# A change to a kernel

A Trainium2 kernel in raw Bass. Each change is traced through the code before it is run; then its result is given, and at the end why.

## The inputs

From the reference program:

~~~python
D_MODEL = 1024
BATCH = 1
SEQ = 256
DEPTH = 2
N_MIXERS = 2
N_CONV_LAYERS = (DEPTH + 1) // 2
N_ATTN_LAYERS = DEPTH // 2
D_FF = 2816
CONV_WIDTH = 31
DIFF_HEAD_DIM = 64
N_DIFF_HEADS = D_MODEL // (2 * DIFF_HEAD_DIM)
Q_BLOCK = 128
EPS = 1e-6
kernel_name = "hybrid_conformer_conv_diff_attn_macaron"
_drawn_inputs = setup_inputs
def setup_inputs(seed: int = 0) -> dict:
    key = jax.random.key(seed)
    ks = jax.random.split(key, 24)
    D, F, W, H, d = D_MODEL, D_FF, CONV_WIDTH, N_DIFF_HEADS, DIFF_HEAD_DIM
    NC, NA = N_CONV_LAYERS, N_ATTN_LAYERS
    nrm = lambda k, shape, s: jax.random.normal(k, shape, jnp.float32) * s
    gain = lambda k, shape: 1.0 + nrm(k, shape, 0.02)
    return {
        "x": nrm(ks[0], (BATCH, SEQ, D), 1.0),
        "ffn_norm": gain(ks[1], (DEPTH, 2, D)),
        "ffn_w_in": nrm(ks[2], (DEPTH, 2, D, 2 * F), D ** -0.5),
        "ffn_w_out": nrm(ks[3], (DEPTH, 2, F, D), F ** -0.5),
        "mix_norm": gain(ks[4], (DEPTH, D)),
        "conv_w_in": nrm(ks[5], (NC, D, 2 * D), D ** -0.5),
        "conv_b_in": nrm(ks[6], (NC, 2 * D), 0.02),
        "conv_dw": nrm(ks[7], (NC, W, D), W ** -0.5),
        "conv_dw_b": nrm(ks[8], (NC, D), 0.02),
        "conv_ln_g": gain(ks[9], (NC, D)),
        "conv_ln_b": nrm(ks[10], (NC, D), 0.02),
        "conv_w_out": nrm(ks[11], (NC, D, D), D ** -0.5),
        "conv_b_out": nrm(ks[12], (NC, D), 0.02),
        "attn_w_qkv": nrm(ks[13], (NA, D, 3 * D), D ** -0.5),
        "attn_q_norm": gain(ks[14], (NA, d)),
        "attn_k_norm": gain(ks[15], (NA, d)),
        "attn_lq1": nrm(ks[16], (NA, d), 0.1),
        "attn_lk1": nrm(ks[17], (NA, d), 0.1),
        "attn_lq2": nrm(ks[18], (NA, d), 0.1),
        "attn_lk2": nrm(ks[19], (NA, d), 0.1),
        "attn_subln_g": gain(ks[20], (NA, 2 * d)),
        "attn_w_out": nrm(ks[21], (NA, D, D), D ** -0.5),
    }
def setup_inputs(seed=0):
    import zlib
    import numpy as np
    out = dict(_drawn_inputs(seed))
    spreads = {}
    factors = {'ffn_norm': 3.373,
     'mix_norm': 2.917,
     'conv_b_in': 3.73,
     'conv_ln_g': 3.484,
     'conv_ln_b': 3.742,
     'attn_q_norm': 7.459,
     'attn_k_norm': 7.827,
     'attn_subln_g': 6.488}
    for name, (base, spread) in spreads.items():
        noise = np.random.default_rng([zlib.crc32(name.encode()), seed]).standard_normal(out[name].shape)
        drawn = base * np.exp(spread * noise) if base else spread * noise
        out[name] = __import__('jax').numpy.asarray(drawn.astype(out[name].dtype))
    for name, factor in factors.items():
        out[name] = (out[name] * factor).astype(out[name].dtype)
    return out
~~~

## The kernel

This version passes the check below. Parts that the changes do not touch are left out, as marked.

~~~python
import math
from contextlib import ExitStack
import numpy as np
import concourse.bass as bass
from concourse import mybir
ALU = mybir.AluOpType
ACT = mybir.ActivationFunctionType
F32 = mybir.dt.float32
F32R = mybir.dt.float32r
AX_X = mybir.AxisListType.X
P = 128
D = 1024
T = 256
TT = T // P
KT = D // P
F = 2816
W = 31
PAD = W - 1
H = 8
DH = 64
EPS = 1e-6
DEPTH = 2
LAMBDA_INIT = 0.8 - 0.6 * math.exp(-0.3 * 1)
FAR = 1e36
CH = 256
FCH = F // CH
BANK = 512
UNIT = 2048
HALF = UNIT // 2
RAW = 3
# ... lines 31 to 36 stand in the diff
UNIT0, CHUNK0, FFN0 = [], [], []
_u = _c = _f = 0
for _kind, _, _, _chunks in STAGES:
    UNIT0.append(_u)
    CHUNK0.append(_c)
    FFN0.append(_f)
    _u += 2 * _chunks + SECOND[_kind]
    _c += _chunks
# ... lines 45 to 51 stand in the diff
def trunk(nc, x, ffn_norm, ffn_w_in, ffn_w_out, mix_norm, conv_w_in, conv_b_in, conv_dw, conv_dw_b,
          conv_ln_g, conv_ln_b, conv_w_out, conv_b_out, attn_w_qkv, attn_q_norm, attn_k_norm,
          attn_lq1, attn_lk1, attn_lq2, attn_lk2, attn_subln_g, attn_w_out, shape_consts, out):
    with ExitStack() as ctx:
        def sb(name, shape, dt=F32):
            return ctx.enter_context(nc.sbuf_tensor(name, shape, dt))
        def sem(name):
            return ctx.enter_context(nc.semaphore(name))
# ... lines 60 to 62 left out
        xs = sb("xs", [P, TT, D])
        xg = sb("xg", [P, TT, D])
        gain = sb("gain", [P, 2, D])
        a_hi = sb("a_hi", [P, KT, T], F32R)
        a_lo = sb("a_lo", [P, KT, T], F32R)
        h_hi = sb("h_hi", [P, 2, 2, T], F32R)
        h_lo = sb("h_lo", [P, 2, 2, T], F32R)
        hs = sb("hs", [P, 2, TT, CH])
        hid, sil = hs[:, 0, :, :], hs[:, 1, :, :]
        junk = sb("junk", [P, 2, BANK], mybir.dt.bfloat16)
        consts = sb("consts", [P, P + 2 * P])
        ident = consts[:, 0:P]
        dist = consts[:, P:3 * P]
        ss = sb("ss", [P, 6, TT, 2])
        rstd = sb("rstd", [P, 6, TT])
        msq = sb("msq", [P, 6, TT])
        exponent = sb("exponent", [P, 8])
        mix = sb("mix", [P, MIX])
        acc = ctx.enter_context(nc.psum_tensor("acc", [P, 4, BANK], F32))
        pg = ctx.enter_context(nc.psum_tensor("pg", [P, 2, BANK], F32))
        pt = ctx.enter_context(nc.psum_tensor("pt", [P, 2, BANK], F32))
# ... lines 84 to 107 stand in the diff
        qT = mix[:, at:at + H * T].rearrange("p (h n) -> p h n", h=H)
        at += H * T
        kT = mix[:, at:at + H * T].rearrange("p (h n) -> p h n", h=H)
# ... lines 111 to 130 left out
        raw_ready = [sem(f"raw_ready{i}") for i in range(RAW)]
        hi_done = sem("hi_done")
        lo_done = sem("lo_done")
# ... lines 134 to 139 stand in the diff
        turned = sem("turned")
        a_hi_done = sem("a_hi_done")
        a_lo_done = sem("a_lo_done")
        ss_done = sem("ss_done")
        mean_done = sem("mean_done")
        power_done = sem("power_done")
# ... lines 146 to 148 left out
        chunk_out = sem("chunk_out")
        hid_turned = sem("hid_turned")
        h_hi_done = sem("h_hi_done")
        h_lo_done = sem("h_lo_done")
# ... lines 153 to 159 stand in the diff
        u_turned = sem("u_turned")
        pad_zero = sem("pad_zero")
# ... lines 162 to 168 stand in the diff
        s_lo_done = sem("s_lo_done")
        at_loaded = sem("at_loaded")
        lam_sum = sem("lam_sum")
# ... lines 172 to 184 left out
        on_done = sem("on_done")
        on_turned = sem("on_turned")
# ... lines 187 to 192 stand in the diff
                return ffn_w_in[layer, which].rearrange("(k p) n -> p k n", p=P), F
            if kind == "conv":
                return conv_w_in[0].rearrange("(k p) n -> p k n", p=P), D
# ... lines 196 to 201 left out
        def _(sp):
# ... lines 203 to 205 left out
            def load_first(s, n, c, part, i=0):
# ... lines 207 to 210 left out
                for g in range(2):
                    if apart is not None:
                        sp.dma_start(dst[:, :, g * CH:(g + 1) * CH],
                                     src[:, rows, bass.ds(c * CH + g * apart, CH)]).then_inc(raw_ready[n % RAW], 16)
# ... lines 215 to 248 left out
            for half in range(2):
                for t in range(TT):
                    sp.wait_ge(x_ready, 4 * 5 + 2 * half + t + 1)
                    sp.dma_start(out[0, t * P:(t + 1) * P, half * BANK:(half + 1) * BANK],
                                 xs[:, t, half * BANK:(half + 1) * BANK]).then_inc(out_stored, 16)
            sp.wait_ge(out_stored, 16 * 4)
# ... lines 255 to 271 stand in the diff
            for n, (kind, a, t) in enumerate(POWERS):
                src, dst = {"turn": lambda: (msq[:, a, :], rstd[:, a, :]), "ln": lambda: (ln_v, ln_r),
                            "qk": lambda: (grp[:, t, :], grr[:, t, :]), "out": lambda: (grp[:, a, :], grr[:, a, :])}[kind]()
                pool.wait_ge(mean_done, n + 1)
                nc.gpsimd.tensor_tensor(dst, src, exponent[:, 0:src.shape[-1]], ALU.pow).then_inc(power_done, 1)
                if kind == "turn" and a < 4:
                    pool.wait_ge(xg_ready, 4 * (a + 1))
                    load_gain(a + 2)
                if kind == "turn" and a == CONV:
# ... lines 281 to 286 stand in the diff
                        for c in range(2):
                            for b, v in enumerate((attn_q_norm, attn_k_norm)):
# ... lines 289 to 291 left out
                    for b, v in enumerate((attn_lq1, attn_lk1, attn_lq2, attn_lk2)):
                        pool.dma_start(lam4[:, b, :], v[0].partition_broadcast(P)).then_inc(at_loaded, 16)
        @block.tensor
        def _(pe):
            def unit_ready(n, i=0):
                pe.wait_ge(lo_done, 2 * (n + 1) + i * 2 * RING)
            def products(dst, stat_hi, stat_lo, moves, first, last, begins, ends=None):
                for j, (m_hi, _) in enumerate(moves):
                    mm = pe.matmul(dst[j], stat_hi, m_hi, start=first, stop=False)
                    if begins and j == 0:
                        mm.then_inc(unit_begun, 1)
# ... lines 303 to 308 left out
            def first_unit(n, part, banks, hooks=(), i=0):
                unit_ready(n, i)
                hi, lo = w_hi[n % RING], w_lo[n % RING]
                for k in range(4):
                    if k < len(hooks) and hooks[k] is not None:
                        hooks[k]()
                    kt = 4 * part + k
                    cols = slice(k * BANK, (k + 1) * BANK)
                    for t in range(TT):
                        tok = slice(t * P, (t + 1) * P)
                        end = kt == KT - 1
                        products([banks[t]], a_hi[:, kt, tok], a_lo[:, kt, tok], [(hi[:, cols], lo[:, cols])],
                                 kt == 0, end, k == 0 and t == 0, chunk_done if end else None)
# ... lines 322 to 342 left out
            def turn(r, half):
                for t in range(TT):
                    pe.wait_ge(xg_ready, 4 * r + 2 * half + t + 1)
                    if half:
                        pe.wait_ge(a_lo_done, 4 * r + t + 1)
                    for k in range(4):
                        mm = pe.transpose(pt[:, t, k * P:(k + 1) * P],
                                          xg[:, t, half * BANK + k * P:half * BANK + (k + 1) * P], ident)
# ... lines 351 to 361 stand in the diff
                        for t in range(TT):
                            mm = pe.transpose(pt[:, 0, (2 * k + t) * P:(2 * k + t + 1) * P],
                                              hid[:, t, k * P:(k + 1) * P], ident)
                    mm.then_inc(hid_turned, 1)
                def hidden_ready(c, i=0):
                    pe.wait_ge(h_lo_done, FCH * f + c + 1 + i * 2)
                def left(slot):
# ... lines 369 to 379 stand in the diff
                    hidden_ready(c - 1, i)
                    second_unit(n + 2, left((c - 1) % 2), first, False, lambda: turn_hidden(c, i), i)
# ... lines 382 to 390 left out
            def conv(s):
                u, c0 = UNIT0[s], CHUNK0[s]
                chunks = STAGES[s][3]
                def turn_u(c):
                    pe.wait_ge(chunk_out, 2 * (c0 + c + 1))
                    if c >= 2:
                        pe.wait_ge(u_placed, c - 1)
                    for k in range(2):
                        for t in range(TT):
                            mm = pe.transpose(pt[:, c % 2, (2 * k + t) * P:(2 * k + t + 1) * P],
                                              hid[:, t, k * P:(k + 1) * P], ident)
                    mm.then_inc(u_turned, 1)
                turn(s, 0)
                a_ready(s, 0)
                for c in range(chunks):
                    banks = [(acc if c % 2 else pg)[:, t, :] for t in range(TT)]
                    if c >= 2:
                        pe.wait_ge(chunk_out, 2 * (c0 + c - 1))
                    mid = (lambda: turn(s, 1)) if c == 0 else (lambda: turn_u(c - 1))
                    first_unit(u + 2 * c, 0, banks, (None, None, mid))
# ... lines 411 to 432 stand in the diff
                    pe.wait_ge(s_lo_done, w + 1)
                    second_unit(u + 2 * chunks + w, a_left(w), w == 0, w == KT // 2 - 1)
            def attn(s):
                u, c0 = UNIT0[s], CHUNK0[s]
                def turn_q(c):
                    for t in range(TT):
# ... lines 439 to 441 left out
                        for k in range(4):
                            mm = pe.transpose(pt[:, t, k * P:(k + 1) * P],
                                              xg[:, 0, t * BANK + k * P:t * BANK + (k + 1) * P], ident)
                        mm.then_inc(q_turned, 1)
# ... lines 446 to 532 left out
        def _(act):
            def round_half(n, half, i=0):
                if half == 0:
                    act.wait_ge(raw_ready[n % RAW], 32 * (n // RAW + 1) + i * (32 * RING // RAW))
                    if n >= RING:
                        act.wait_ge(unit_begun, n - RING + 2 + i * RING)
                cols = slice(half * HALF, (half + 1) * HALF)
                nc.scalar.copy(w_hi[n % RING][:, cols], raw[n % RAW][:, cols]).then_inc(hi_done, 1)
            def tick(n, i=0, mid=None):
                if n + AHEAD < UNITS:
                    round_half(n + AHEAD, 0, i)
                if mid is not None:
                    mid()
                if n + AHEAD < UNITS:
                    round_half(n + AHEAD, 1, i)
            def turn(r, half):
                for t in range(TT):
                    act.wait_ge(turned, 4 * r + 2 * half + t + 1)
                    nc.scalar.copy(a_hi[:, 4 * half:4 * half + 4, t * P:(t + 1) * P],
                                   pt[:, t, :].rearrange("p (k n) -> p k n", k=4)).then_inc(a_hi_done, 1)
                for t in range(TT):
                    if r == 0:
                        act.wait_ge(x_loaded, 32)
                    else:
                        act.wait_ge(x_ready, 4 * (r - 1) + 2 * half + t + 1)
                    if 4 * r + 2 * half + t >= 2:
                        act.wait_ge(ss_done, 4 * r + 2 * half + t - 1)
                    nc.scalar.activation(junk[:, t, :], xs[:, t, half * BANK:(half + 1) * BANK], ACT.Square,
                                         accum_out=ss[:, r, t, half:half + 1]).then_inc(ss_done, 1)
            def ffn(s):
                f, u, c0 = FFN0[s], UNIT0[s], CHUNK0[s]
# ... lines 564 to 577 stand in the diff
                tick(u + 2, 0, lambda: hidden(0))
                def chunk(c, i, skip_first):
# ... lines 580 to 595 left out
            def conv(s):
                u, c0 = UNIT0[s], CHUNK0[s]
# ... lines 598 to 628 stand in the diff
                u, c0 = UNIT0[s], CHUNK0[s]
                def squares(c):
                    for t in range(TT):
                        act.wait_ge(chunk_out, 2 * (c0 + c) + t + 1)
                        nc.scalar.activation(xg[:, 1, t * BANK:(t + 1) * BANK], vv[:, t, 0:BANK],
                                             ACT.Square).then_inc(sq_done, 1)
                def place_q(c):
                    dst, a = (qT, 0) if c % 2 == 0 else (kT, 1)
                    if c == 0:
                        act.wait_ge(at_loaded, 16 * 9)
                    for t in range(TT):
                        act.wait_ge(q_turned, 2 * c + t + 1)
                        nc.scalar.activation(dst[:, 4 * (c // 2):4 * (c // 2) + 4, t * P:(t + 1) * P],
                                             pt[:, t, :].rearrange("p (k n) -> p k n", k=4), ACT.Copy,
                                             scale=gq[:, a:a + 1]).then_inc(q_placed, 1)
# ... lines 644 to 680 left out
                for n in range(H + 1, 2 * H):
                    exps(n)
                    if n == H + 2:
                        act.wait_ge(o_done, H)
                        nc.scalar.activation(xg[:, 1, :], pg[:, :, :].rearrange("p a n -> p (a n)"), ACT.Square).then_inc(osq_done, 1)
# ... lines 686 to 689 left out
                nc.scalar.activation(xg[:, 1, :], pg[:, :, :].rearrange("p a n -> p (a n)"), ACT.Square).then_inc(osq_done, 1)
                tick(u + 12)
                for t in range(TT):
                    for j in range(2):
                        act.wait_ge(on_turned, 2 * t + j + 1)
                        nc.scalar.activation(a_hi[:, 4 * j:4 * j + 4, t * P:(t + 1) * P],
                                             pt[:, j, :].rearrange("p (k n) -> p k n", k=4), ACT.Copy,
# ... lines 697 to 705 stand in the diff
        def _(dve):
            links = [0]
            def link(ins):
                links[0] += 1
                ins.then_inc(step, 1)
                dve.wait_ge(step, links[0])
            def power_ready(*key):
                dve.wait_ge(power_done, POWER_AT[key] + 1)
            def rest_half(n, half, i=0):
                dve.wait_ge(hi_done, 2 * n + half + 1 + i * 2 * RING)
                cols = slice(half * HALF, (half + 1) * HALF)
                nc.vector.tensor_tensor(w_lo[n % RING][:, cols], raw[n % RAW][:, cols],
                                        w_hi[n % RING][:, cols].bitcast(F32), ALU.subtract).then_inc(lo_done, 1)
            def tick(n, i=0, mid=None):
                if n + AHEAD < UNITS:
                    rest_half(n + AHEAD, 0, i)
                if mid is not None:
                    mid()
                if n + AHEAD < UNITS:
                    rest_half(n + AHEAD, 1, i)
            def update(r, half, scale):
                cols = slice(half * BANK, (half + 1) * BANK)
                for t in range(TT):
                    if r:
                        dve.wait_ge(acc_done, 4 * (r - 1) + 2 * half + t + 1)
                        nc.vector.scalar_tensor_tensor(out=xs[:, t, cols], in0=acc[:, 2 * t + half, :], scalar=scale,
                                                       in1=xs[:, t, cols], op0=ALU.mult, op1=ALU.add).then_inc(x_ready, 1)
                    if r < len(STAGES):
                        if r:
# ... lines 735 to 741 stand in the diff
                for t in range(TT):
                    dve.wait_ge(a_hi_done, 4 * r + 2 * half + t + 1)
                    dst = (slice(None), slice(4 * half, 4 * half + 4), slice(t * P, (t + 1) * P))
                    nc.vector.tensor_tensor(a_lo[dst], pt[:, t, :].rearrange("p (k n) -> p k n", k=4),
                                            a_hi[dst].bitcast(F32), ALU.subtract).then_inc(a_lo_done, 1)
            def token_factors(r):
                dve.wait_ge(ss_done, 4 * (r + 1))
                link(nc.vector.tensor_tensor(msq[:, r, :], ss[:, r, :, 0], ss[:, r, :, 1], ALU.add))
# ... lines 750 to 755 stand in the diff
                turn_rest(s, 1)
                token_factors(s)
            def ffn(s):
                f, u, c0 = FFN0[s], UNIT0[s], CHUNK0[s]
# ... lines 760 to 766 stand in the diff
                    dve.wait_ge(h_hi_done, FCH * f + c + 1 + i * 2)
                    nc.vector.tensor_tensor(h_lo[:, c % 2, :, :].rearrange("p k n -> p (k n)"), pt[:, 0, :],
                                            h_hi[:, c % 2, :, :].rearrange("p k n -> p (k n)").bitcast(F32),
                                            ALU.subtract).then_inc(h_lo_done, 1)
# ... lines 771 to 791 left out
            def conv(s):
                u, c0 = UNIT0[s], CHUNK0[s]
                chunks = STAGES[s][3]
                def glu(c):
# ... lines 796 to 854 stand in the diff
                u, c0 = UNIT0[s], CHUNK0[s]
                def lambdas():
                    dve.wait_ge(at_loaded, 16 * 9)
                    for a in range(2):
                        link(nc.vector.tensor_tensor(lprod, lam4[:, 2 * a, :], lam4[:, 2 * a + 1, :], ALU.mult))
                        mm = nc.vector.reduce_sum(lsum[:, a:a + 1], lprod, AX_X)
                        if a == 0:
                            link(mm)
                    mm.then_inc(lam_sum, 1)
                def take(c):
                    src = [(acc[:, 2 + t, :] if c % 2 else pg[:, t, :]) for t in range(TT)]
                    for t in range(TT):
                        dve.wait_ge(chunk_done, 2 * (c0 + c) + t + 1)
                        cols = slice(0, BANK) if c < 4 else slice((c - 4) * BANK, (c - 3) * BANK)
                        nc.vector.tensor_scalar(vv[:, t, cols], src[t], rstd[:, s, t:t + 1], None,
                                                ALU.mult).then_inc(chunk_out, 1)
# ... lines 871 to 951 left out
                for t in range(TT):
                    for j in range(2):
                        dve.wait_ge(o_hi_done, 2 * t + j + 1)
                        dst = (slice(None), slice(4 * j, 4 * j + 4), slice(t * P, (t + 1) * P))
                        nc.vector.scalar_tensor_tensor(out=a_lo[dst], in0=pt[:, j, :].rearrange("p (k n) -> p k n", k=4),
                                                       scalar=gs, in1=a_hi[dst].bitcast(F32), op0=ALU.mult,
# ... lines 958 to 966 stand in the diff
            update(len(STAGES), 0, 0.5)
            update(len(STAGES), 1, 0.5)
# ... lines 969 to 981 left out
    consts = np.concatenate([np.eye(P), np.where(away < 0, FAR, away)], axis=1).astype(np.float32)
# ... lines 983 to 987 left out
~~~

## The check

Each version is built for the chip and then run in the instruction-level simulator with its race detector on. The run must end, and the outputs must be finite and agree with the reference within bounds. A version can fail by a data race, a semaphore race, a deadlock, NaN or inf, wrong values, a read of memory that it has not written, or a refusal by the build. The simulator fills memory that was never written with NaN and refuses most reads of bytes that still belong to an earlier tile.

## Change 1, to the kernel above

~~~diff
--- before.py
+++ after.py
@@ -31,6 +31,11 @@
 RING = 6
 AHEAD = 4
 MIX = 7600
+VK = 4
+PK = KT - VK
+DIAGS = 3
+ROWS = W + 3
+HEAD, STEP, TAIL = 3, DIAGS, 1
 STAGES = [("ffn", 0, 0, FCH), ("conv", 0, 0, 2 * D // BANK), ("ffn", 0, 1, FCH),
           ("ffn", 1, 0, FCH), ("attn", 1, 0, 3 * D // BANK), ("ffn", 1, 1, FCH)]
 SECOND = {"ffn": FCH, "conv": KT // 2, "attn": KT // 2}
@@ -45,7 +50,7 @@
     _f += _kind == "ffn"
 UNITS = _u
 CONV, ATTN = 1, 4
-POWERS = [("turn", 0, 0), ("turn", 1, 0), ("ln", 0, 0), ("ln", 1, 0), ("turn", 2, 0), ("turn", 3, 0), ("turn", 4, 0)] \
+POWERS = [("turn", 0, 0), ("turn", 1, 0), ("ln", 0, 0), ("turn", 2, 0), ("turn", 3, 0), ("turn", 4, 0)] \
     + [("qk", c, t) for c in range(4) for t in range(TT)] + [("out", 0, 0), ("out", 1, 0), ("turn", 5, 0)]
 POWER_AT = {key: n for n, key in enumerate(POWERS)}
 QK_CHUNKS = [0, 2, 1, 3, 4, 5]
@@ -84,24 +89,29 @@
         at = 0
         ab = mix[:, at:at + TT * BANK].rearrange("p (t n) -> p t n", t=TT)
         at += TT * BANK
-        sg = mix[:, at:at + TT * CH].rearrange("p (t n) -> p t n", t=TT)
-        at += TT * CH
-        up = mix[:, at:at + KT * (PAD + T)].rearrange("p (k n) -> p k n", k=KT)
-        at += KT * (PAD + T)
+        sg = sil
+        up = mix[:, at:at + VK * (PAD + T)].rearrange("p (k n) -> p k n", k=VK)
+        at += VK * (PAD + T)
         cv = mix[:, at:at + KT * T].rearrange("p (k n) -> p k n", k=KT)
         at += KT * T
-        taps = mix[:, at:at + KT * W].rearrange("p (k w) -> p k w", k=KT)
-        at += KT * W
-        chan = mix[:, at:at + 3 * KT].rearrange("p (a k) -> p a k", a=3)
-        at += 3 * KT
+        rows = cv[:].rearrange("p k n -> p (k n)")[0:ROWS, 0:D]
+        chan = mix[:, at:at + KT * ROWS].rearrange("p (k w) -> p k w", k=KT)
+        at += KT * ROWS
+        tap_hi = mix[:, at:at + PK * W].rearrange("p (k w) -> p k w", k=PK).bitcast(F32R)
+        at += PK * W
+        tap_lo = mix[:, at:at + PK * W].rearrange("p (k w) -> p k w", k=PK)
+        at += PK * W
         b_out = mix[:, at:at + D]
         at += D
-        bn = mix[:, at:at + 12].rearrange("p (a s) -> p a s", a=2)
-        at += 12
-        mv = mix[:, at:at + 2]
-        at += 2
-        ln_v, ln_r = mix[:, at:at + 1], mix[:, at + 1:at + 2]
-        at += 2
+        bn = mix[:, at:at + 24].rearrange("p (t a s) -> p t a s", t=TT, a=2)
+        at += 24
+        mv = mix[:, at:at + 4].rearrange("p (t a) -> p t a", t=TT)
+        at += 4
+        ln_v, ln_r, ln_b = mix[:, at:at + 2], mix[:, at + 2:at + 4], mix[:, at + 4:at + 5]
+        at += 5
+        in_h = [h[:].rearrange("p a k n -> p (a k n)") for h in (h_hi, h_lo)]
+        diag_hi, diag_lo = (h[:, 0:DIAGS * P].rearrange("p (s n) -> p s n", n=P) for h in in_h)
+        up_hi, up_lo = (h[:, DIAGS * P:DIAGS * P + 2 * (PAD + T)].rearrange("p (k n) -> p k n", k=2) for h in in_h)
         assert at <= MIX
         b_in = xg
         at = 0
@@ -134,6 +144,7 @@
         unit_begun = sem("unit_begun")
         x_loaded = sem("x_loaded")
         consts_loaded = sem("consts_loaded")
+        gain0_loaded = sem("gain0_loaded")
         gain_loaded = [sem("gain_loaded0"), sem("gain_loaded1")]
         x_ready = sem("x_ready")
         xg_ready = sem("xg_ready")
@@ -153,7 +164,16 @@
         acc_done = sem("acc_done")
         out_stored = sem("out_stored")
         step = sem("step")
-        cv_loaded = sem("cv_loaded")
+        rows_loaded = sem("rows_loaded")
+        rows_turned = sem("rows_turned")
+        chan_set = sem("chan_set")
+        tap_lo_set = sem("tap_lo_set")
+        b_out_loaded = sem("b_out_loaded")
+        up_lo_set = sem("up_lo_set")
+        diag_hi_set = sem("diag_hi_set")
+        diag_lo_set = sem("diag_lo_set")
+        diag_used = sem("diag_used")
+        cv_taken = sem("cv_taken")
         bin_loaded = sem("bin_loaded")
         sig_done = sem("sig_done")
         ab_done = sem("ab_done")
@@ -162,7 +182,8 @@
         u_placed = sem("u_placed")
         tap_done = sem("tap_done")
         c_turned = sem("c_turned")
-        ln_done = sem("ln_done")
+        ln_b_set = sem("ln_b_set")
+        ln_done = [sem(f"ln_done{t}") for t in range(TT)]
         n_turned = sem("n_turned")
         act_done = sem("act_done")
         s_hi_done = sem("s_hi_done")
@@ -187,6 +208,19 @@
         o_hi_done = sem("o_hi_done")
         o_lo_done = sem("o_lo_done")
         block = ctx.enter_context(nc.Block())
+        def over_taps(engine, pair, do, after_head=None):
+            def at_tap(j, i):
+                for b in range(2):
+                    do(2 * (pair * W + j) + b, 2 * pair + b, j if type(i) is int else i * STEP + j, i)
+            for j in range(HEAD):
+                at_tap(j, 0)
+            if after_head is not None:
+                after_head()
+            with engine.Fori(0, (W - HEAD - TAIL) // STEP) as i:
+                for j in range(HEAD, HEAD + STEP):
+                    at_tap(j, i)
+            for j in range(W - TAIL, W):
+                at_tap(j, 0)
         def w_in_source(s):
             kind, layer, which, _ = STAGES[s]
             if kind == "ffn":
@@ -255,17 +289,13 @@
         @block.gpsimd
         def _(pool):
             gains = [ffn_norm[0, 0], mix_norm[0], ffn_norm[0, 1], ffn_norm[1, 0], mix_norm[1], ffn_norm[1, 1]]
-            pool.dma_start(consts[:, :], shape_consts).then_inc(consts_loaded, 16)
             def load_gain(n):
                 pool.dma_start(gain[:, n % 2, :], gains[n].partition_broadcast(P)).then_inc(gain_loaded[n % 2], 16)
-            load_gain(0)
             load_gain(1)
-            with nc.allow_non_contiguous_dma(reason="per-channel vectors, once"):
-                for k in range(KT):
-                    pool.dma_start(taps[:, k, :], conv_dw[0, :, k * P:(k + 1) * P].rearrange("w p -> p w")).then_inc(cv_loaded, 16)
-                for a, v in enumerate((conv_dw_b, conv_ln_g, conv_ln_b)):
-                    pool.dma_start(chan[:, a, :], v[0].rearrange("(k p) -> p k", p=P)).then_inc(cv_loaded, 16)
-            pool.dma_start(b_out, conv_b_out[0].partition_broadcast(P)).then_inc(cv_loaded, 16)
+            pool.dma_start(rows[0:W, :], conv_dw[0]).then_inc(rows_loaded, 16)
+            for a, v in enumerate((conv_dw_b, conv_ln_g, conv_ln_b)):
+                pool.dma_start(rows[W + a:W + a + 1, :], v).then_inc(rows_loaded, 16)
+            pool.dma_start(b_out, conv_b_out[0].partition_broadcast(P)).then_inc(b_out_loaded, 16)
             nc.gpsimd.memset(up[:, :, 0:PAD], 0.0).then_inc(pad_zero, 1)
             nc.gpsimd.memset(exponent[:, :], -0.5).then_inc(exponent_set, 1)
             pool.wait_ge(exponent_set, 1)
@@ -281,6 +311,19 @@
                     pool.wait_ge(turned, 4 * (CONV + 1))
                     pool.dma_start(b_in[:].rearrange("p t n -> p (t n)"),
                                    conv_b_in[0].partition_broadcast(P)).then_inc(bin_loaded, 16)
+                    pool.wait_ge(tap_lo_set, 1)
+                    def lower(d, k, tap, i):
+                        if d >= DIAGS:
+                            pool.wait_ge(diag_used, d - DIAGS + 1 + i * 2 * STEP)
+                        nc.gpsimd.tensor_tensor(diag_lo[:, d % DIAGS, :], ident,
+                                                tap_lo[:, k, bass.ds(tap, 1)].to_broadcast([P, P]),
+                                                ALU.mult).then_inc(diag_lo_set, 1)
+                    pool.wait_ge(acc_done, 4 * CONV)
+                    pool.wait_ge(pad_zero, 1)
+                    for padded in (up_hi, up_lo):
+                        nc.gpsimd.tensor_copy(padded[:, :, 0:PAD], up[:, 0:2, 0:PAD]).then_inc(pad_zero, 1)
+                    for pair in range(PK // 2):
+                        over_taps(pool, pair, lower)
                 if kind == "turn" and a == CONV + 1:
                     pool.wait_ge(x_ready, 4 * (CONV + 1))
                     with nc.allow_non_contiguous_dma(reason="per-feature vectors, once"):
@@ -351,11 +394,15 @@
                     mm.then_inc(turned, 1)
             def a_ready(r, half):
                 pe.wait_ge(a_lo_done, 4 * r + 2 * half + 2)
+            def turn_rows():
+                pe.wait_ge(rows_loaded, 16 * 4)
+                for k in range(KT):
+                    mm = pe.transpose(acc[:, 3, k * ROWS:(k + 1) * ROWS], rows[:, k * P:(k + 1) * P], ident[0:ROWS, 0:ROWS])
+                mm.then_inc(rows_turned, 1)
             def ffn(s):
                 f, u, c0 = FFN0[s], UNIT0[s], CHUNK0[s]
                 banks = [pg[:, t, :] for t in range(TT)]
-                def banks_free(c, i=0):
-                    pe.wait_ge(chunk_out, 2 * (c0 + c) + i * 4)
+                banks0 = [acc[:, 2 * t, :] for t in range(TT)]
                 def turn_hidden(c, i=0):
                     pe.wait_ge(chunk_out, 2 * (c0 + c + 1) + i * 4)
                     for k in range(2):
@@ -369,11 +416,12 @@
                     return lambda k: (h_hi[:, slot, k, :], h_lo[:, slot, k, :])
                 turn(s, 0)
                 a_ready(s, 0)
-                first_unit(u, 0, banks, (None, None, lambda: turn(s, 1)))
+                first_unit(u, 0, banks0, (None, None, lambda: turn(s, 1)))
                 a_ready(s, 1)
-                first_unit(u + 1, 1, banks)
+                first_unit(u + 1, 1, banks0, (turn_rows,) if s == 0 else ())
                 def chunk(c, b, i, first):
-                    banks_free(c, i)
+                    if c > 1:
+                        pe.wait_ge(chunk_out, 2 * (c0 + c) + i * 4)
                     n = u + 2 + 3 * (c - 1)
                     first_unit(n, 0, banks, (None, None, lambda: turn_hidden(c - 1, 0)) if first else (), i)
                     first_unit(n + 1, 1, banks, (), i)
@@ -411,22 +459,38 @@
                     if c == 0:
                         a_ready(s, 1)
                     first_unit(u + 2 * c + 1, 1, banks)
-                turn_u(chunks - 1)
-                for t in range(TT):
-                    for k in range(KT):
-                        if t == 0:
-                            pe.wait_ge(tap_done, 2 * W * (k // 2 + 1))
-                        mm = pe.transpose(acc[:, 2 * t + k // 4, (k % 4) * P:(k % 4 + 1) * P],
-                                          cv[:, k, t * P:(t + 1) * P], ident)
-                    mm.then_inc(c_turned, 1)
-                pe.wait_ge(u_placed, chunks)
+                for pair in range(PK // 2):
+                    first = chunks - PK // 2 + pair
+                    if pair:
+                        pe.wait_ge(u_placed, first + 1)
+                    pe.wait_ge(up_lo_set, pair + 1)
+                    pe.wait_ge(pad_zero, 3)
+                    def shifted(d, k, tap, i):
+                        pe.wait_ge(diag_hi_set, d + 1 + i * 2 * STEP)
+                        pe.wait_ge(diag_lo_set, d + 1 + i * 2 * STEP)
+                        dst = acc[:, 2 - 2 * pair + k % 2, 0:T]
+                        d_hi, d_lo = diag_hi[:, d % DIAGS, :], diag_lo[:, d % DIAGS, :]
+                        u_hi, u_lo = up_hi[:, k % 2, bass.ds(tap, T)], up_lo[:, k % 2, bass.ds(tap, T)]
+                        begins, ends = d % (2 * W) < 2, d % (2 * W) >= 2 * W - 2
+                        pe.matmul(dst, d_hi, u_hi, start=begins, stop=False)
+                        pe.matmul(dst, d_hi, u_lo, start=False, stop=False)
+                        pe.matmul(dst, d_lo, u_hi, start=False, stop=ends).then_inc(diag_used, 1)
+                    over_taps(pe, pair, shifted, (lambda: turn_u(chunks - 1)) if pair == 0 else None)
+                for a, k0 in ((1, 4), (0, 0)):
+                    for t, banks in enumerate((pg, pt)):
+                        for k in range(k0, k0 + 4):
+                            if t == 0 and k % 2 == 0:
+                                if k < VK:
+                                    pe.wait_ge(tap_done, W * (k + 2))
+                                else:
+                                    pe.wait_ge(cv_taken, k - VK + 2)
+                            mm = pe.transpose(banks[:, a, (k % 4) * P:(k % 4 + 1) * P], cv[:, k, t * P:(t + 1) * P], ident)
+                        mm.then_inc(c_turned, 1)
                 for j in range(KT // 2):
-                    if j >= 2:
-                        pe.wait_ge(act_done, j - 1)
                     for t in range(TT):
-                        pe.wait_ge(ln_done, t + 1)
+                        pe.wait_ge(ln_done[t], 1)
                         for k in range(2):
-                            mm = pe.transpose(pt[:, j % 2, k * T + t * P:k * T + (t + 1) * P],
+                            mm = pe.transpose((pg if j < 2 else pt)[:, j % 2, k * T + t * P:k * T + (t + 1) * P],
                                               xg[:, t, (2 * j + k) * P:(2 * j + k + 1) * P], ident)
                     mm.then_inc(n_turned, 1)
                 for w in range(KT // 2):
@@ -564,14 +628,31 @@
                 def gate(c, i=0):
                     for t in range(TT):
                         act.wait_ge(chunk_done, 2 * (c0 + c) + t + 1 + i * 4)
-                        nc.scalar.activation(sil[:, t, :], pg[:, t, 0:CH], ACT.Silu,
+                        src = pg[:, t, 0:CH] if c else acc[:, 2 * t, 0:CH]
+                        nc.scalar.activation(sil[:, t, :], src, ACT.Silu,
                                              scale=rstd[:, s, t:t + 1]).then_inc(silu_done, 1)
                 def hidden(c, i=0):
                     act.wait_ge(hid_turned, FCH * f + c + 1 + i * 2)
                     nc.scalar.copy(h_hi[:, c % 2, :, :].rearrange("p k n -> p (k n)"), pt[:, 0, :]).then_inc(h_hi_done, 1)
-                turn(s, 0)
-                tick(u)
-                turn(s, 1)
+                if s == 0:
+                    round_half(0, 0)
+                    round_half(0, 1)
+                    turn(s, 0)
+                    round_half(1, 0)
+                    round_half(1, 1)
+                    turn(s, 1)
+                    for n in range(2, AHEAD):
+                        round_half(n, 0)
+                        round_half(n, 1)
+                    tick(u)
+                    act.wait_ge(rows_turned, 1)
+                    nc.scalar.copy(chan[:].rearrange("p k w -> p (k w)"), acc[:, 3, 0:KT * ROWS]).then_inc(chan_set, 1)
+                    act.wait_ge(chan_set, 1)
+                    nc.scalar.copy(tap_hi, chan[:, VK:KT, 0:W]).then_inc(chan_set, 1)
+                else:
+                    turn(s, 0)
+                    tick(u)
+                    turn(s, 1)
                 tick(u + 1)
                 act.wait_ge(power_done, POWER_AT["turn", s, 0] + 1)
                 gate(0)
@@ -598,31 +679,50 @@
                 chunks = STAGES[s][3]
                 def place(c):
                     act.wait_ge(u_turned, c + 1)
-                    nc.scalar.copy(up[:, 2 * c:2 * c + 2, PAD:PAD + T],
+                    dst = up[:, 2 * c:2 * c + 2, :] if 2 * c < VK else up_hi
+                    if 2 * c > VK:
+                        act.wait_ge(diag_used, W * (2 * c - VK))
+                    nc.scalar.copy(dst[:, :, PAD:PAD + T],
                                    pt[:, c % 2, :].rearrange("p (k n) -> p k n", k=2)).then_inc(u_placed, 1)
+                def upper(d, k, tap, i):
+                    if d >= DIAGS:
+                        act.wait_ge(diag_used, d - DIAGS + 1 + i * 2 * STEP)
+                    nc.scalar.activation(diag_hi[:, d % DIAGS, :], ident, ACT.Copy,
+                                         scale=tap_hi[:, k, bass.ds(tap, 1)].bitcast(F32)).then_inc(diag_hi_set, 1)
+                def take(pair):
+                    act.wait_ge(diag_used, 2 * W * (pair + 1))
+                    for b in range(2):
+                        k = VK + 2 * pair + b
+                        nc.scalar.activation(cv[:, k, :], acc[:, 2 - 2 * pair + b, 0:T], ACT.Identity,
+                                             bias=chan[:, k, W:W + 1]).then_inc(cv_taken, 1)
                 turn(s, 0)
                 tick(u)
                 turn(s, 1)
                 for c in range(chunks):
                     if c:
-                        tick(u + 2 * c)
+                        tick(u + 2 * c, 0, lambda: place(c - 1))
                     tick(u + 2 * c + 1)
                     for t in range(TT):
                         act.wait_ge(ab_done, 2 * c + t + 1)
                         nc.scalar.activation(sg[:, t, :], ab[:, t, CH:2 * CH], ACT.Sigmoid).then_inc(sig_done, 1)
-                    if c:
-                        place(c - 1)
+                over_taps(act, 0, upper)
                 place(chunks - 1)
-                tick(u + 2 * chunks)
+                over_taps(act, 1, upper, lambda: take(0))
+                take(1)
+                act.wait_ge(power_done, POWER_AT["ln", 0, 0] + 1)
+                act.wait_ge(ln_b_set, 1)
+                nc.scalar.activation(xg[:, 1, :], pt[:, :, :].rearrange("p a n -> p (a n)"), ACT.Identity,
+                                     bias=ln_b, scale=ln_r[:, 1:2]).then_inc(ln_done[1], 1)
                 for j in range(KT // 2):
                     act.wait_ge(n_turned, j + 1)
                     for k in range(2):
                         kt = 2 * j + k
-                        mm = nc.scalar.activation(cv[:, kt, :], pt[:, j % 2, k * T:(k + 1) * T], ACT.Silu,
-                                                  bias=chan[:, 2, kt:kt + 1], scale=chan[:, 1, kt:kt + 1])
+                        mm = nc.scalar.activation(cv[:, kt, :], (pg if j < 2 else pt)[:, j % 2, k * T:(k + 1) * T], ACT.Silu,
+                                                  bias=chan[:, kt, W + 2:W + 3], scale=chan[:, kt, W + 1:W + 2])
                     mm.then_inc(act_done, 1)
                     act.wait_ge(act_done, j + 1)
                     nc.scalar.copy(a_hi[:, 2 * j:2 * j + 2, :], cv[:, 2 * j:2 * j + 2, :]).then_inc(s_hi_done, 1)
+                tick(u + 2 * chunks)
                 for w in range(1, 4):
                     tick(u + 2 * chunks + w)
             def attn(s):
@@ -697,9 +797,8 @@
                                              scale=gs).then_inc(o_hi_done, 1)
                 for w in range(1, 4):
                     tick(u + 12 + w)
-            for n in range(AHEAD):
-                round_half(n, 0)
-                round_half(n, 1)
+            act.dma_start(gain[:, 0, :], ffn_norm[0, 0].partition_broadcast(P)).then_inc(gain0_loaded, 16)
+            act.dma_start(consts[:, :], shape_consts).then_inc(consts_loaded, 16)
             for s, (kind, _, _, _) in enumerate(STAGES):
                 {"ffn": ffn, "conv": conv, "attn": attn}[kind](s)
         @block.vector
@@ -735,7 +834,10 @@
                             dve.wait_ge(x_ready, 4 * (r - 1) + 2 * half + t + 1)
                         else:
                             dve.wait_ge(x_loaded, 32)
-                        dve.wait_ge(gain_loaded[r % 2], 16 * (r // 2 + 1))
+                        if r:
+                            dve.wait_ge(gain_loaded[r % 2], 16 * ((r + 1) // 2))
+                        else:
+                            dve.wait_ge(gain0_loaded, 16)
                         nc.vector.tensor_tensor(xg[:, t, cols], xs[:, t, cols], gain[:, r % 2, cols],
                                                 ALU.mult).then_inc(xg_ready, 1)
             def turn_rest(r, half):
@@ -750,6 +852,22 @@
                 nc.vector.tensor_scalar(msq[:, r, :], msq[:, r, :], 1.0 / D, EPS, ALU.mult, ALU.add).then_inc(mean_done, 1)
             def enter(s, scale):
                 update(s, 0, scale)
+                if s == 0:
+                    update(s, 1, scale)
+                    rest_half(0, 0)
+                    rest_half(0, 1)
+                    turn_rest(s, 0)
+                    rest_half(1, 0)
+                    rest_half(1, 1)
+                    turn_rest(s, 1)
+                    token_factors(s)
+                    for n in range(2, AHEAD):
+                        rest_half(n, 0)
+                        rest_half(n, 1)
+                    tick(UNIT0[s])
+                    dve.wait_ge(chan_set, 2)
+                    nc.vector.tensor_tensor(tap_lo, chan[:, VK:KT, 0:W], tap_hi.bitcast(F32), ALU.subtract).then_inc(tap_lo_set, 1)
+                    return
                 turn_rest(s, 0)
                 tick(UNIT0[s])
                 update(s, 1, scale)
@@ -760,7 +878,8 @@
                 def gated(c, i=0):
                     for t in range(TT):
                         dve.wait_ge(silu_done, 2 * (FCH * f + c) + t + 1 + i * 4)
-                        nc.vector.scalar_tensor_tensor(out=hid[:, t, :], in0=pg[:, t, CH:2 * CH],
+                        src = pg[:, t, CH:2 * CH] if c else acc[:, 2 * t, CH:2 * CH]
+                        nc.vector.scalar_tensor_tensor(out=hid[:, t, :], in0=src,
                                                        scalar=rstd[:, s, t:t + 1], in1=sil[:, t, :],
                                                        op0=ALU.mult, op1=ALU.mult).then_inc(chunk_out, 1)
                 def hidden(c, i=0):
@@ -796,59 +915,76 @@
                     src = acc if c % 2 else pg
                     for t in range(TT):
                         dve.wait_ge(chunk_done, 2 * (c0 + c) + t + 1)
-                        for g in range(2):
-                            mm = nc.vector.scalar_tensor_tensor(
-                                out=ab[:, t, g * CH:(g + 1) * CH], in0=src[:, t, g * CH:(g + 1) * CH],
-                                scalar=rstd[:, s, t:t + 1],
-                                in1=b_in[:].rearrange("p t n -> p (t n)")[:, g * D + c * CH:g * D + (c + 1) * CH],
-                                op0=ALU.mult, op1=ALU.add)
-                        mm.then_inc(ab_done, 1)
+                        nc.vector.scalar_tensor_tensor(
+                            out=ab[:, t, :].rearrange("p (g n) -> p g n", g=2),
+                            in0=src[:, t, :].rearrange("p (g n) -> p g n", g=2),
+                            scalar=rstd[:, s, t:t + 1], in1=b_in[:, :, c * CH:(c + 1) * CH],
+                            op0=ALU.mult, op1=ALU.add).then_inc(ab_done, 1)
                     for t in range(TT):
                         dve.wait_ge(sig_done, 2 * c + t + 1)
                         nc.vector.tensor_tensor(hid[:, t, :], ab[:, t, 0:CH], sg[:, t, :], ALU.mult).then_inc(chunk_out, 1)
-                def convolve(c):
+                def first_tap(c):
                     dve.wait_ge(u_placed, c + 1)
                     for k in (2 * c, 2 * c + 1):
-                        nc.vector.tensor_scalar(cv[:, k, :], up[:, k, 0:T], taps[:, k, 0:1], chan[:, 0, k:k + 1],
+                        nc.vector.tensor_scalar(cv[:, k, :], up[:, k, 0:T], chan[:, k, 0:1], chan[:, k, W:W + 1],
                                                 ALU.mult, ALU.add).then_inc(tap_done, 1)
-                    base = 2 * W * c
-                    with dve.Fori(0, PAD // 2) as i:
-                        for j in (1, 2):
+                def more_taps(c, start, stop):
+                    with dve.Fori(0, (stop - start) // 2) as i:
+                        for j in (start, start + 1):
                             for b, k in enumerate((2 * c, 2 * c + 1)):
-                                dve.wait_ge(tap_done, base + 2 * (j - 1) + b + 1 + i * 4)
+                                dve.wait_ge(tap_done, 2 * (W * c + j - 1) + b + 1 + i * 4)
                                 nc.vector.scalar_tensor_tensor(
                                     out=cv[:, k, :], in0=up[:, k, bass.ds(i * 2 + j, T)],
-                                    scalar=taps[:, k, bass.ds(i * 2 + j, 1)], in1=cv[:, k, :],
+                                    scalar=chan[:, k, bass.ds(i * 2 + j, 1)], in1=cv[:, k, :],
                                     op0=ALU.mult, op1=ALU.add).then_inc(tap_done, 1)
-                    dve.wait_ge(tap_done, base + 2 * W)
-                dve.wait_ge(cv_loaded, 16 * (KT + 4))
+                def lower_input(c):
+                    dve.wait_ge(u_placed, c + 1)
+                    nc.vector.tensor_tensor(up_lo[:, :, PAD:PAD + T], pt[:, c % 2, :].rearrange("p (k n) -> p k n", k=2),
+                                            up_hi[:, :, PAD:PAD + T].bitcast(F32), ALU.subtract).then_inc(up_lo_set, 1)
                 dve.wait_ge(bin_loaded, 16)
                 dve.wait_ge(pad_zero, 1)
                 power_ready("turn", s, 0)
-                for c in range(chunks):
-                    if c:
-                        tick(u + 2 * c)
-                    tick(u + 2 * c + 1)
-                    glu(c)
-                    if c:
-                        convolve(c - 1)
-                tick(u + 2 * chunks)
-                convolve(chunks - 1)
-                for t in range(TT):
-                    nc.vector.tensor_tensor(xs[:, t, :], xs[:, t, :], b_out, ALU.add)
-                for t in range(TT):
-                    dve.wait_ge(c_turned, t + 1)
-                    for a in range(2):
-                        link(nc.vector.bn_stats(bn[:, a, :], acc[:, 2 * t + a, :]))
-                    link(nc.vector.bn_aggr(mv, bn))
-                    nc.vector.tensor_scalar(ln_v, mv[:, 1:2], EPS, None, ALU.add).then_inc(mean_done, 1)
-                    power_ready("ln", t, 0)
-                    nc.vector.tensor_scalar(xg[:, t, :], acc[:, 2 * t:2 * t + 2, :].rearrange("p a n -> p (a n)"),
-                                            mv[:, 0:1], ln_r, ALU.subtract, ALU.mult).then_inc(ln_done, 1)
+                tick(u + 1)
+                glu(0)
+                tick(u + 2)
+                tick(u + 3)
+                glu(1)
+                first_tap(0)
+                more_taps(0, 1, 5)
+                tick(u + 4)
+                tick(u + 5)
+                glu(2)
+                more_taps(0, 5, 9)
+                tick(u + 6)
+                lower_input(2)
+                tick(u + 7)
+                glu(3)
+                more_taps(0, 9, W)
+                first_tap(1)
+                more_taps(1, 1, 3)
+                lower_input(3)
+                more_taps(1, 3, W)
+                for a in (1, 0):
+                    for t, banks in enumerate((pg, pt)):
+                        dve.wait_ge(c_turned, (2 - 2 * a) + t + 1)
+                        mm = nc.vector.bn_stats(bn[:, t, a, :], banks[:, a, :])
+                        if a == 0:
+                            link(mm)
+                            link(nc.vector.bn_aggr(mv[:, t, :], bn[:, t, :, :]))
+                nc.vector.tensor_scalar(ln_v, mv[:, :, 1], EPS, None, ALU.add).then_inc(mean_done, 1)
+                power_ready("ln", 0, 0)
+                nc.vector.scalar_tensor_tensor(out=ln_b, in0=mv[:, 1, 0:1], scalar=-1.0, in1=ln_r[:, 1:2],
+                                               op0=ALU.mult, op1=ALU.mult).then_inc(ln_b_set, 1)
+                nc.vector.tensor_scalar(xg[:, 0, :], pg[:, :, :].rearrange("p a n -> p (a n)"),
+                                        mv[:, 0, 0:1], ln_r[:, 0:1], ALU.subtract, ALU.mult).then_inc(ln_done[0], 1)
                 for j in range(KT // 2):
                     dve.wait_ge(s_hi_done, j + 1)
                     nc.vector.tensor_tensor(a_lo[:, 2 * j:2 * j + 2, :], cv[:, 2 * j:2 * j + 2, :],
                                             a_hi[:, 2 * j:2 * j + 2, :].bitcast(F32), ALU.subtract).then_inc(s_lo_done, 1)
+                dve.wait_ge(b_out_loaded, 16)
+                tick(u + 2 * chunks)
+                for t in range(TT):
+                    nc.vector.tensor_tensor(xs[:, t, :], xs[:, t, :], b_out, ALU.add)
                 for w in range(1, 4):
                     tick(u + 2 * chunks + w)
             def attn(s):
@@ -958,9 +1094,6 @@
                                                        op1=ALU.subtract).then_inc(o_lo_done, 1)
                 for w in range(1, 4):
                     tick(u + 12 + w)
-            for n in range(AHEAD):
-                rest_half(n, 0)
-                rest_half(n, 1)
             for s, (kind, _, _, _) in enumerate(STAGES):
                 enter(s, 0.5 if s and STAGES[s - 1][0] == "ffn" else 1.0)
                 {"ffn": ffn, "conv": conv, "attn": attn}[kind](s)
~~~

### Trace

1. Inventory, in diff order.
- Constants VK=4, PK=4, DIAGS=3, ROWS=34, HEAD/STEP/TAIL=3/3/1. POWERS loses one "ln".
- `mix` is re-laid: `sg` becomes `sil`, `up` has 4 rows, and `rows` aliases `cv`. `chan`, `tap_hi`, `tap_lo`, `bn`, `mv`, `ln_*` are new or resized. The diag and padded buffers alias `h_hi`/`h_lo`.
- New semaphores; `ln_done` becomes a list; `over_taps` is added.
- Pool: gain 0 and consts DMAs move to ACT. Row DMAs, pad copies and `lower` are added.
- PE: `turn_rows` into acc bank 3; ffn chunk 0 into acc banks 0 and 2; the wait before chunk 1 goes. Diagonal matmuls use acc 2,3 then 0,1; LN transposes go to pg/pt.
- ACT: stage 0 order, chan/tap copies, `place`, `upper`, `take`, half of LN, a later tick.
- DVE: gain waits, stage 0 entry, gated source, fused glu, split taps, `lower_input`, LN, and the b_out add moved, with `tick(u + 2 * chunks)`, behind LN.

2. Space in `mix`: ab 1024, up 4*286 = 1144 (2168), cv 2048 (4216), chan 272 (4488), taps 248 (4736), b_out 1024 (5760), then 33, giving 5793 <= 7600. Each `h` holds 1024 per partition; diag 384 + padded 572 = 956 fits.

3. `over_taps`: head j = 0..2, Fori of (31-3-1)/3 = 9 trips with j = 3..5, tail j = 30. Trip 0 has taps 3-5, trip 4 has 15-17, trip 8 has 27-29. Each trip adds 6 diagonals and 6 % 3 = 0, so the static slot holds. The tail has d = 60,61; pair 1 starts at d = 62, slot 2, following d = 61 in slot 1. The slot wait `d - DIAGS + 1 + i * 2 * STEP` frees exactly the previous holder. Start is set on d%62 < 2, one per bank, and stop on 60,61. Banks 2,3 then 0,1 keep the groups apart.

4. Can the diagonal loop deadlock? After six diagonals PE runs `turn_u(3)`, which needs glu(3). That needs the c=3 sigmoids, which ACT issues before `over_taps(act, 0, upper)`. DVE `lower_input(2)` needs place(2), inside ACT's tick(u+6), after turn_u(2), which needs glu(2); DVE issued glu(2) earlier. Pool reaches its loop after tap_lo_set 1 and acc_done 4, both from earlier work. Pair 1 needs place(3), which needs diag_used 62. No cycle.

5. Are `up_hi`/`up_lo` overwritten early? place(3) waits diag_used 31*2 = 62, all of pair 0. `lower_input(3)` waits u_placed 4, behind it. The pads carry pad_zero 2 and 3, and PE waits for 3. The old h readers finished before acc_done 4.

6. Weight startup: DVE rests units 0, 1, 2, 3, then 4, in ACT's order. PE's first unit waits lo_done 2. `turn_rows` sits in unit 1 and ACT waits for it only after tick(u), so DVE's tick(0) has its hi_done 10. Later second units write acc bank 3 only after h_lo_done, behind ACT's chan copy. Row loads need 64 and receive 64. The columns 31, 32, 33 are bias, LN gain, LN bias, matching `W`, `W + 1`, `W + 2`.

7. ffn chunk 0 in acc 0,2: update half 0 reads banks 0 and 2 before xg_ready, for which `turn(s, 0)` waits. Half 1 reads 1 and 3. Chunk 1's pg was last read in the preceding stage, and no chunk 0 uses it. Gain counts for r = 1..5 are 16, 16, 32, 32, 48, matching the loads.

8. Tap counts on DVE: trips 2, 2, 11 for c=0 cover taps 1..30; for c=1, 1 and 14 trips. Waits begin at 2*31*c+1+b and advance 4 per trip. PE wants 62 and 124, the totals reached. cv_taken thresholds 2 and 4 match.

9. LayerNorm: c_turned runs a=1 (1,2), a=0 (3,4), matching `(2 - 2 * a) + t + 1`. The unlinked bn_stats of a=1 precede a linked one, so in-order completion covers them. POWERS and mean_done stay aligned with one two-column "ln". ACT reads pt while DVE reads pg, and both stat reads are finished. PE writes pg after ln_done[0] and pt (j=2) after ln_done[1], so the dropped act_done wait is not needed with four banks.

10. The moved xs add: `nc.vector.tensor_tensor(xs[:, t, :], xs[:, t, :], b_out, ALU.add)` carries no increment. Before, `link(nc.vector.bn_stats(...))` followed; waiting on `step` from a later DVE instruction proved the adds done. Now three ticks follow, then `update(2, 0, 1.0)` reads `in1=xs[:, t, cols]`. Does any wait in between descend from a DVE completion after the adds?
 With u = UNIT0[1], tick(u+9) waits hi_done for unit u+13, tick(u+10) for u+14, tick(u+11) for u+15. Raw has three slots, so u+15 can depend on lo_done of u+12 at latest, and that rest is in tick(u+8), before the adds. The acc_done wait comes from PE, whose last unit u+11 needs the rest from tick(u+7), and s_lo_done 4 also precedes the adds. The first lo_done after the adds belongs to u+13, wanted for raw u+16, which ACT rounds at tick(u+12), after update(2,0) on DVE. `x_ready` is waited only after the read. No printed path orders write before read.

11. Does queue order suffice? The Trainium skill's VectorE page says the drain does not make a same-engine read-after-write safe; a semaphore is wanted, though one intervening op removed the staleness measured there. Here six subtractions intervene, so values would be right. The kernel itself guards such pairs: `junk`, two slots apart on ACT, has the wait `ss_done, 4 * r + 2 * half + t - 1` although another activation lies between; `lprod` is linked too. That suggests a checker that counts semaphores rather than distance. Second_unit's body is left out and might hold another wait, but none printed supplies the edge.

12. Forecast: arithmetic, banks and counts hold everywhere traced. The one open place is the xs add losing its following `step` wait, a same-engine read-after-write on xs without a semaphore between stage 1 and update(2, 0). If the detector demands that edge, it reports a data race there first. If it accepts DVE queue order, the version passes, the riskiest access then being `up_lo`, closed by diag_used 62. The race is weighed slightly higher.

Verdict before the run: it fails with a data race (chance of passing: 45 in 100).

### Result

The version failed with a data race.

~~~text
RaceCondition: Single-core race (core 0)
READ(xs) without proper synchronization with prior op WRITE(xs) which is DVE instruction #306, but this READ is only synchronized with DVE instructions through #305.
Prior Instruction I-5968 : DVE TensorTensor out=[dt.float32@xs_set:[[2048, 128], [1, 1024]]] in=[dt.float32@xs_set:[[2048, 128], [1, 1024]], dt.float32@mix_set+4736:[[7600, 128], [1, 1024]]] op=AluOpType.add 
Current Instruction I-5983 : DVE TensorScalarPtr wait:S[acc_done]>=5 out=[dt.float32@xs_set:[[2048, 128], [1, 512]]] in=[dt.float32@acc_set:[[2048, 128], [1, 512]], 1, dt.float32@xs_set:[[2048, 128], [1, 512]]] op0=AluOpType.mult reverse0=False op1=AluOpType.add reverse1=False apply_transpose=False is_tensor_scalar_addr=False is_scalar_tensor_tensor=True is_tensor_tensor_scan=False negate_second_output=False  update:S[x_ready]++1
~~~

## Trying a fix

Steps 10 and 11 found this. Instruction #306, I-5968, is the `t == 0` add of `b_out`; I-5983, waiting `acc_done` 5, is `update(2, 0, 1.0)` at `t == 0`, covered only through #305. A completion wait or an explicit drain must stand between the adds and that read; here `link` on each add supplies the wait.

~~~diff
--- before.py
+++ after.py
@@ -985,5 +985,5 @@
                 tick(u + 2 * chunks)
                 for t in range(TT):
-                    nc.vector.tensor_tensor(xs[:, t, :], xs[:, t, :], b_out, ALU.add)
+                    link(nc.vector.tensor_tensor(xs[:, t, :], xs[:, t, :], b_out, ALU.add))
                 for w in range(1, 4):
                     tick(u + 2 * chunks + w)
~~~

Each add now raises `step`, and DVE waits for that count before its next instruction, so both halves of `xs` are written before `update` reads them. `links` is counted at build time and this place is outside any Fori, so the later counts stay in line. The wait is for DVE's own completed work and adds no cycle. The remaining risk is a fault in stages 2 to 5, where the relocated chunk 0 banks and gain counts traced clean. Chance of passing: 87 in 100.

The patched version passed the check.

The run confirms that the race on `xs` is gone and that the check finds no other fault in the later stages; the patched version was not run on a chip. The patch cures the fault with slightly more order than needed: the wait between the two adds is surplus, since they touch different `t` and a completion wait behind the second covers both in DVE's in-order queue. It keeps the whole change and gives up issuing the adds unwaited.

## Why change 1 failed

The message shows the rule: before a DVE read, some wait or an explicit drain must prove that the earlier DVE write of the same bytes has completed. Before the change, `link(nc.vector.bn_stats(...))` stood behind the adds and supplied that wait.

On a chip, not run, harm is unlikely. The Trainium skill's VectorE page says drain alone does not protect a same-engine read-after-write, but its measured staleness vanished with one intervening op. Here the other add and six subtractions intervene.

The trace in hindsight. The forecast was right, though held at 45 percent for a pass. Step 10 decided it: it found the lost `step` wait and limited the backward reach to the rest of u+12, the work just before the adds. Step 12 left open whether the checker accepts DVE queue order, which step 11 doubted; the message settles that it does not.

Step 10's raw-slot argument rests on the left-out load loop, and step 11 notes that the body of `second_unit` is unseen; the failing run showed that no wait there supplied the edge.

To carry over. When an instruction without its own increment is moved on a queue, find which later wait used to prove it complete, and check that such a wait or an explicit drain still stands between its new place and the next access to its output, even on the same engine (PE's matmuls among themselves apart, which complete in program order, unless they write one PSUM bank and quadrant from different row tiles of one tiling mode).
